# A change to a kernel

A Trainium2 kernel in Tile. Each change is traced through the code before it is run; then its result is given, and at the end why.

## The inputs

From the reference program:

~~~python
D_MODEL = 1024
BATCH = 1
SEQ = 256
DEPTH = 2
HEAD_DIM = 64
D_MIX = D_MODEL
N_HEADS_TOTAL = D_MIX // HEAD_DIM
N_HEADS_DIL = N_HEADS_TOTAL // 2
N_LRU_BLOCKS = N_HEADS_TOTAL // 4
N_HEADS_SB = N_HEADS_TOTAL // 4
W_DIL = N_HEADS_DIL * HEAD_DIM
W_LRU = N_LRU_BLOCKS * HEAD_DIM
W_SB = N_HEADS_SB * HEAD_DIM
D_IN = 4 * W_DIL + 2 * W_LRU + 4 * W_SB
ROPE_DIM = HEAD_DIM // 4
ROPE_THETA = 500000.0
DILATED_PATTERNS = ((128, 1), (512, 4), (2048, 16))
CONV_WIDTH = 4
LRU_C = 8.0
Q_BLOCK = 128
EPS = 1e-6
kernel_name = 'hybrid_dilated_rglru_stickbreaking'
_drawn_inputs = setup_inputs
def setup_inputs(seed: int = 0) -> dict:
    key = jax.random.key(seed)
    ks = jax.random.split(key, 13)
    f32 = jnp.float32
    x = jax.random.normal(ks[0], (BATCH, SEQ, D_MODEL), f32)
    norm_gain = 1.0 + 0.02 * jax.random.normal(ks[1], (DEPTH, D_MODEL), f32)
    w_in = jax.random.normal(ks[2], (DEPTH, D_MODEL, D_IN), f32) * D_MODEL ** -0.5
    conv_w = jax.random.normal(ks[3], (DEPTH, CONV_WIDTH, W_LRU), f32) * CONV_WIDTH ** -0.5
    conv_b = 0.01 * jax.random.normal(ks[4], (DEPTH, W_LRU), f32)
    gate_a_w = jax.random.normal(ks[5], (DEPTH, N_LRU_BLOCKS, HEAD_DIM, HEAD_DIM), f32) * HEAD_DIM ** -0.5
    gate_a_b = 0.01 * jax.random.normal(ks[6], (DEPTH, N_LRU_BLOCKS, HEAD_DIM), f32)
    gate_x_w = jax.random.normal(ks[7], (DEPTH, N_LRU_BLOCKS, HEAD_DIM, HEAD_DIM), f32) * HEAD_DIM ** -0.5
    gate_x_b = 0.01 * jax.random.normal(ks[8], (DEPTH, N_LRU_BLOCKS, HEAD_DIM), f32)
    u = jax.random.uniform(ks[9], (DEPTH, W_LRU), f32, minval=0.9, maxval=0.999)
    a0 = u ** (1.0 / LRU_C)
    lru_lambda = jnp.log(a0) - jnp.log1p(-a0)
    w_out = jax.random.normal(ks[10], (DEPTH, D_MIX, D_MODEL), f32) * D_MIX ** -0.5
    final_gain = 1.0 + 0.02 * jax.random.normal(ks[11], (D_MODEL,), f32)
    return {'x': x, 'norm_gain': norm_gain, 'w_in': w_in, 'conv_w': conv_w, 'conv_b': conv_b,
            'gate_a_w': gate_a_w, 'gate_a_b': gate_a_b, 'gate_x_w': gate_x_w, 'gate_x_b': gate_x_b,
            'lru_lambda': lru_lambda, 'w_out': w_out, 'final_gain': final_gain}
def setup_inputs(seed=0):
    import zlib
    import numpy as np
    out = dict(_drawn_inputs(seed))
    spreads = {}
    factors = {'norm_gain': 4.688,
     'conv_b': 3.54,
     'gate_a_b': 29.979,
     'gate_x_b': 26.581,
     'final_gain': 8.008}
    for name, (base, spread) in spreads.items():
        noise = np.random.default_rng([zlib.crc32(name.encode()), seed]).standard_normal(out[name].shape)
        drawn = base * np.exp(spread * noise) if base else spread * noise
        out[name] = __import__('jax').numpy.asarray(drawn.astype(out[name].dtype))
    for name, factor in factors.items():
        out[name] = (out[name] * factor).astype(out[name].dtype)
    return out
~~~

## The kernel

This version passes the check below. Lines that stand in the diff are not repeated here, as marked.

~~~python
from contextlib import ExitStack
import numpy as np
import concourse.bass as bass
import concourse.tile as tile
from concourse import mybir
from concourse._compat import with_exitstack
F32 = mybir.dt.float32
F32R = mybir.dt.float32r
BF16 = mybir.dt.bfloat16
AF = mybir.ActivationFunctionType
ALU = mybir.AluOpType
P = 128
S = 256
D = 1024
L = 2
NT = S // P
NK = D // P
HD = 64
NHA = 8
NHC = 4
EPS = 1e-6
# ... lines 22 to 27 stand in the diff
C_TRI = 640
C_W = 768
SM_P = 16
SM_W = 512
# ... lines 32 to 40 stand in the diff
    sb = ctx.enter_context(tc.tile_pool(name="sb", bufs=1))
    wk = ctx.enter_context(tc.tile_pool(name="wk", bufs=2))
    pp = ctx.enter_context(tc.tile_pool(name="pp", bufs=4, space=bass.MemoryType.PSUM))
    at = ctx.enter_context(tc.tile_pool(name="at", bufs=1, space=bass.MemoryType.PSUM))
    def psum(pool, tag):
        return pool.tile([P, 512], F32, name=tag, tag=tag)
    def scr(w):
        return wk.tile([P, 512], F32, name="scr", tag="scr", bufs=9)[:, 0:w]
    def dep(inst, on):
        tc.add_manual_dep(inst.ins, on.ins.name,
                          mybir.DependencyInfo(mybir.DependencyClass.NoSync, mybir.DependencyReason.DATA))
        return inst
    def table(name):
        return tc.keep_in_program_order(act.preload_act_table_set(name))
# ... lines 55 to 62 stand in the diff
        st = wst.tile([P, 2048], F32, name="st", tag="st")
        hi = wsp.tile([P, 2048], F32R, name="whi", tag="whi")
        lo = wsp.tile([P, 2048], F32R, name="wlo", tag="wlo")
        w = 2048 // parts
        for i in range(parts):
            if between:
                between(i)
            cs = slice(i * w, i * w + w)
            nc.sync.dma_start(out=st[:, cs], in_=wpack[l, c][:, cs])
            n = max(1, w // 512)
            for j in range(n):
                ss = slice(i * w + j * (w // n), i * w + (j + 1) * (w // n))
                act.activation(hi[:, ss], st[:, ss], AF.Copy)
# ... lines 76 to 94 stand in the diff
    epst = cst.tile([P, 1], F32, name="epst")
# ... lines 96 to 113 stand in the diff
        dep(act.activation(rstd, ln, AF.Exp, scale=-0.5), nl)
        return rstd
    def split_psum(ps, hi, lo):
        act.activation(hi, ps, AF.Copy)
        dve.tensor_sub(lo, ps, hi.bitcast(F32))
    def mm3(ps, lhs, rhs, n, first, last):
        lh, ll = lhs
        rh, rl = rhs
        seq = [(lh, rh), (lh, rl), (ll, rh)]
        for i, (a, b) in enumerate(seq):
            for k in range(n):
                m = pe.matmul(ps, a(k), b(k), start=first and i == 0 and k == 0, stop=last and i == 2 and k == n - 1)
                if i == 0 and k == 0:
                    f = m
        return f, m
    c8 = cst.tile([P, L * 2], F32, name="c8")
    nc8 = cst.tile([P, L * 2], F32, name="nc8")
    def log_sigmoid_lambda():
        lam = prm_t.rearrange("p l (b j) -> p (l b) j", b=2)[:, :, 7:8].rearrange("p b j -> p (b j)")
# ... lines 133 to 155 stand in the diff
    gw_t = cst.tile([P, L, SM_W], F32, name="gw_t")
    gn = cst.tile([P, D], F32, name="gn", tag="gn", bufs=2)
    gf = cst.tile([P, D], F32, name="gf", tag="gn", bufs=2)
    for l in range(L):
        prm = prm_t[:, l, :].rearrange("p (b j) -> p b j", b=2)
        gw = gw_t[:, l, :].rearrange("p (g b c) -> p g b c", g=2, b=2)
        if l > 0:
            xh = sb.tile([P, NK, S], F32R, name="xh", tag="xh")
            xl = sb.tile([P, NK, S], F32R, name="xl", tag="xl")
        yh = sb.tile([P, NK, S], F32R, name="yh", tag="yh")
        yl = sb.tile([P, NK, S], F32R, name="yl", tag="yl")
        def proj_a(ps, w, t, kb, nk, cw, first, last):
            v = [a.rearrange("p (k c) -> p k c", c=cw) for a in w]
            ts_ = slice(t * P, t * P + P)
            return mm3(ps, [lambda k, a=a: a[:, kb + k, ts_] for a in (xh, xl)],
# ... lines 171 to 177 stand in the diff
                           [lambda k, a=a: a[:, k, b * P:(b + 1) * P] for a in v],
                           [lambda k, a=a: a[:, k, :] for a in (xh, xl)], NK, True, True)
                if prev is not None:
                    dep(f, prev)
                prev = m
            return ps
# ... lines 184 to 190 stand in the diff
                for half in range(2):
                    xn = scr(512)
                    cs = slice(half * 512, half * 512 + 512)
                    dve.scalar_tensor_tensor(xn, xres[:, t, cs], rstd, gn[:, cs], ALU.mult, ALU.mult)
                    tp = at.tile([P, 512], F32, name="tr", tag="tr", bufs=1)
                    for j in range(4):
                        pe.transpose(tp[:, j * P:(j + 1) * P], xn[:, j * P:(j + 1) * P], ident)
# ... lines 198 to 204 stand in the diff
                for k in range(4):
                    for t in range(NT):
# ... lines 207 to 217 stand in the diff
            for i in range(2):
                proj_a(av_ps[1], av_w[i], 1, 4 * i, 4, 512, i == 0, i == 1)
        f, _ = proj_a(cv_ps[:, 256:512], cv_w, 1, 0, 8, 256, True, True)
        dep(f, m)
        if l == 0:
            rstd0 = [rms_stats(t) for t in range(NT)]
            rb_ps = at.tile([P, 512], F32, name="y", tag="y", bufs=1)
            for t in range(NT):
                dg = scr(P)
                dve.tensor_scalar(dg, ident, rstd0[t], None, ALU.mult)
                pe.matmul(rb_ps[:, t * P:(t + 1) * P], ones, dg, start=True, stop=True)
            dve.tensor_copy(rb, rb_ps[:, 0:S])
        va = sb.tile([P, NT, 512], F32, name="va", tag="va")
        vc = sb.tile([P, NT, 256], F32, name="vc", tag="vc")
        for t in range(NT):
            sc = rstd0[t] if l == 0 else 1.0
            act.activation(va[:, t, :], av_ps[t], AF.Copy, scale=sc)
            act.activation(vc[:, t, :], cv_ps[:, t * 256:(t + 1) * 256], AF.Copy, scale=sc)
        def scaled(dst, ps, sc=1.0):
            if l == 0:
                a, b = rows(ps)
                dve.scalar_tensor_tensor(dst, a, sc, b, ALU.mult, ALU.mult)
            else:
                act.activation(dst, v2(ps), AF.Copy, scale=sc)
        bx_ps = proj_b(CH_BX)
        bxp = sb.tile([P, 2, 259], F32, name="bxp", tag="bxp")
        dve.memset(bxp[:, :, 0:3], 0.0)
        scaled(bxp[:, :, 3:259], bx_ps)
        xc = sb.tile([P, 2, S], F32, name="xc", tag="xc")
        for b in range(2):
            dve.tensor_scalar(xc[:, b, :], bxp[:, b, 3:259], prm[:, b, 3:4], prm[:, b, 4:5], ALU.mult, ALU.add)
            for j in (2, 1, 0):
                dve.scalar_tensor_tensor(xc[:, b, :], bxp[:, b, j:j + 256], prm[:, b, j:j + 1], xc[:, b, :],
                                         ALU.mult, ALU.add)
        if l == 0:
            nc.sync.dma_start(out=gw_t, in_=gatew)
            nc.sync.dma_start(out=rp, in_=rope)
            log_sigmoid_lambda()
# ... lines 256 to 261 stand in the diff
        it = sb.tile([P, 2, S], F32, name="it", tag="it")
        th = sb.tile([P, 2, S], F32, name="th", tag="th")
        for g, dst in ((0, rt), (1, it)):
            ps = at.tile([P, 512], F32, name="s", tag="s", bufs=2)
            for b in range(2):
                pe.matmul(ps[:, b * 256:(b + 1) * 256], gw[:, g, b, :], xc[:, b, :], start=True, stop=True)
                dep(act.activation(dst[:, b, :], ps[:, b * 256:(b + 1) * 256], AF.Sigmoid,
                                   bias=prm[:, b, 5 + g:6 + g]), sig)
        for b in range(2):
            o = 2 * l + b
            dep(act.activation(th[:, b, :], rt[:, b, :], AF.Tanh, scale=nc8[:, o:o + 1]), sig)
        def silu(dst, ps):
            sg = v2(scr(512))
            src = v2(ps)
            if l == 0:
                src = v2(scr(512))
                scaled(src, ps)
            dep(act.activation(sg, src, AF.Sigmoid), sig)
            dve.tensor_mul(dst, src, sg)
        bg = sb.tile([P, 2, S], F32, name="bg", tag="bg")
        ag = sb.tile([P, 4, S], F32, name="ag", tag="ag")
        cg = sb.tile([P, 2, S], F32, name="cg", tag="cg")
        silu(bg, proj_b(CH_BG))
        for i in range(2):
            silu(ag[:, 2 * i:2 * i + 2, :], proj_b(CH_AG + i))
        silu(cg, proj_b(CH_CG))
        nl = table("natural_log_exp_and_others")
        def expo(*a, **k):
            return dep(act.activation(*a, **k), nl)
        av = sb.tile([P, 2, S], F32, name="av", tag="av")
        for b in range(2):
            o = 2 * l + b
            expo(av[:, b, :], rt[:, b, :], AF.Exp, scale=c8[:, o:o + 1])
        dve.tensor_mul(it, it, xc)
        a2 = v2(scr(512))
        dve.tensor_mul(a2, av, av)
        dve.scalar_tensor_tensor(a2, a2, 1.0, th, ALU.add, ALU.mult)
        expo(th, a2, AF.Ln, bias=tiny)
        expo(th, th, AF.Exp, scale=0.5)
        dve.tensor_mul(it, it, th)
        for b in range(2):
            dve.tensor_tensor_scan(rt[:, b, :], av[:, b, :], it[:, b, :], 0.0, ALU.mult, ALU.add)
        def emit_y(src, gate, k0, n):
            dst = v2(scr(n * S), n)
            dve.tensor_mul(dst, src, gate)
# ... lines 307 to 359 stand in the diff
            cc, ss = [tab[:, i:i + 1, :].broadcast_to([P, 2, S]) for i in range(2)]
            sw = scr(512)
            dve.stream_shuffle(sw, ps, SHUF)
            dve.tensor_mul(dst, v2(ps), cc)
            dve.tensor_mul(v2(sw), v2(sw), ss)
            dve.tensor_add(dst, dst, v2(sw))
# ... lines 366 to 409 stand in the diff
        stick_breaking()
        for i in range(2):
# ... lines 412 to 440 stand in the diff
    con = np.zeros((P, C_W), f)
    con[:, C_ID:C_ID + P] = np.eye(P, dtype=f)
    nm = np.full((P, 384), -8 * BIG, f)
    for t0, c0, n in ((0, 0, 128), (128, 128, 256)):
        d = (t0 + np.arange(P))[:, None] - np.arange(n)[None, :]
        c = (d <= 128).astype(int) + (d % 4 == 0) + (d % 16 == 0)
        c = np.where(d >= 0, c, 0)
        nm[:, c0:c0 + n] = np.where(c > 0, 8 * np.log(np.maximum(c, 1).astype(np.float64)), -8 * BIG)
    con[:, C_NM:C_NM + 384] = nm
    i = np.arange(P)
    con[:, C_CM:C_CM + P] = np.where(i[:, None] < i[None, :], 0.0, -BIG)
    con[:, C_TRI:C_TRI + P] = np.where(i[:, None] >= i[None, :], -1.0, 0.0)
    return con
def _rope_table():
    f = np.float32
    pos = np.arange(S, dtype=f)
    inv = f(500000.0) ** (-np.arange(0, 16, 2, dtype=f) / f(16))
    ang = (pos[:, None] * inv[None, :]).astype(f)
    cos, sin = np.cos(ang).T, np.sin(ang).T
    tab = np.zeros((P, 2, S), f)
    tab[:, 0] = 1.0
    for h in range(2):
        r = h * HD
        tab[r:r + 8, 0] = tab[r + 8:r + 16, 0] = cos
        tab[r:r + 8, 1] = -sin
        tab[r + 8:r + 16, 1] = sin
    return tab
def _pack_weights(w_in, w_out):
    wp = np.empty((L, NCH, P, 2048), np.float32)
    narrow = ((CH_CV, 3072), (CH_BX, 2048), (CH_BG, 2304), (CH_AG, 1536), (CH_AG + 1, 1792), (CH_CG, 3328),
              (CH_CQ, 2560), (CH_CK, 2816), (CH_AQ, 0), (CH_AQ + 1, 256), (CH_AK, 512), (CH_AK + 1, 768))
    yk = (4, 5, 6, 7, 0, 1, 2, 3)
    for l in range(L):
        wi = w_in[l].reshape(NK, P, 3584)
        for h in range(2):
            wp[l, CH_AV + h] = wi[4 * h:4 * h + 4, :, 1024:1536].transpose(1, 0, 2).reshape(P, 2048)
        for c, col in narrow:
            wp[l, c] = wi[:, :, col:col + 256].transpose(1, 0, 2).reshape(P, 2048)
        wo = w_out[l].reshape(NK, P, D)
        for h in range(2):
            for n in range(2):
                blk = np.stack([wo[k, :, n * 512:n * 512 + 512] for k in yk[4 * h:4 * h + 4]])
                wp[l, CH_O + 2 * h + n] = blk.transpose(1, 0, 2).reshape(P, 2048)
    return wp
def _pack_small(conv_w, conv_b, gate_a_w, gate_a_b, gate_x_w, gate_x_b, lru_lambda):
    pr = np.zeros((P, L, SM_P), np.float32)
    gw = np.zeros((P, L, SM_W), np.float32)
    for l in range(L):
        for b in range(2):
            r = slice(b * P, b * P + P)
            o = 8 * b
            pr[:, l, o:o + 4] = conv_w[l][:, r].T
            pr[:, l, o + 4] = conv_b[l][r]
            pr[:, l, o + 5] = gate_a_b[l].reshape(-1)[r]
            pr[:, l, o + 6] = gate_x_b[l].reshape(-1)[r]
            pr[:, l, o + 7] = lru_lambda[l][r]
            for g, w in enumerate((gate_a_w, gate_x_w)):
                c = (g * 2 + b) * P
                for j in range(2):
                    gw[j * HD:(j + 1) * HD, l, c + j * HD:c + (j + 1) * HD] = w[l, 2 * b + j]
    return pr, gw
def _arrays(x, norm_gain, w_in, conv_w, conv_b, gate_a_w, gate_a_b, gate_x_w, gate_x_b,
            lru_lambda, w_out, final_gain):
    x, norm_gain, w_in, conv_w, conv_b, gate_a_w, gate_a_b, gate_x_w, gate_x_b, lru_lambda, w_out, final_gain = [
        np.asarray(a) for a in (x, norm_gain, w_in, conv_w, conv_b, gate_a_w, gate_a_b, gate_x_w, gate_x_b,
                                lru_lambda, w_out, final_gain)]
    x2 = x.reshape(S, D)
# ... lines 508 to 519 stand in the diff
def kernel(x, norm_gain, w_in, conv_w, conv_b, gate_a_w, gate_a_b, gate_x_w, gate_x_b,
           lru_lambda, w_out, final_gain):
    import concourse.bacc as bacc
    from concourse.bass_utils import run_bass_kernel_spmd
    arrays = _arrays(x, norm_gain, w_in, conv_w, conv_b, gate_a_w, gate_a_b, gate_x_w, gate_x_b,
                     lru_lambda, w_out, final_gain)
    nc = bacc.Bacc("TRN2", target_bir_lowering=False, num_devices=1)
    args = [nc.dram_tensor(n, a.shape, F32, kind="ExternalInput").ap() for n, a in arrays.items()]
    args.append(nc.dram_tensor("out", (S, D), F32, kind="ExternalOutput").ap())
    with tile.TileContext(nc) as tc:
        trunk_kernel(tc, *args)
    r = run_bass_kernel_spmd(nc, [arrays], core_ids=[0])
    return r.results[0]["out"].reshape(1, S, D)
~~~

## The check

Each version is built for the chip and then run in the instruction-level simulator with its race detector on. The run must end, and the outputs must be finite and agree with the reference within bounds. A version can fail by a data race, a semaphore race, a deadlock, NaN or inf, wrong values, a read of memory that it has not written, or a refusal by the build. The simulator fills memory that was never written with NaN and refuses most reads of bytes that still belong to an earlier tile. Tile gives a tile its slot at its first write; tiles of one tag take their slots in the order in which the code first writes them, while other ready work may be reordered; a deadlock over slots is found when the kernel is built. The race detector takes semaphore waits and drains, with what follows from them, as order. Queue order serves between TensorE's matmuls and transposes, except in the row-tile case below; on another engine it does not order a compute instruction's write after an earlier compute instruction's read, whatever the distance. It also counts as data races, when nothing orders them, two engines on one PSUM bank and 32-partition quadrant, reads included; two matmuls from different row tiles of one tiling mode into one bank and quadrant; and two Pool instructions in which different Q7 cores both read or both write the same 16 partitions, the cores being counted from each operand's start partition. A wait on an engine's compute instruction covers its earlier compute instructions. Most reads of SBUF or PSUM bytes last written under another tensor's name are refused, padding included.

## Change 1, to the kernel above

~~~diff
--- before.py
+++ after.py
@@ -22,6 +22,7 @@
 LRU_C = 8.0
 BIG = 1e30
 NCH = 18
+AHEAD = 2
 C_ID = 0
 C_NM = 128
 C_CM = 512
@@ -32,9 +33,9 @@
 SHUF = list(range(8, 16)) + list(range(0, 8)) + list(range(16, 32))
 CH_AV, CH_CV, CH_BX, CH_BG, CH_AG, CH_CG, CH_CQ, CH_CK, CH_AQ, CH_AK, CH_O = 0, 2, 3, 4, 5, 7, 8, 9, 10, 12, 14
 @with_exitstack
-def trunk_kernel(ctx: ExitStack, tc: tile.TileContext, x, xt, wpack, prm_d, gatew, gains, gaint, consts, rope, out):
+def trunk_kernel(ctx: ExitStack, tc: tile.TileContext, x, xt, wpack, prm_d, gatew, gains, consts, rope, out):
     nc = tc.nc
-    act, dve, pe = nc.scalar, nc.vector, nc.tensor
+    act, dve, pe, gps = nc.scalar, nc.vector, nc.tensor, nc.gpsimd
     cst = ctx.enter_context(tc.tile_pool(name="cst", bufs=1))
     wst = ctx.enter_context(tc.tile_pool(name="wst", bufs=3))
     wsp = ctx.enter_context(tc.tile_pool(name="wsp", bufs=4))
@@ -55,8 +56,6 @@
     def v2(a, n=2):
         return a.rearrange("p (b t) -> p b t", b=n)
     nl = act.preload_act_table_set("natural_log_exp_and_others")
-    gt = cst.tile([P, NK], F32, name="gt")
-    nc.sync.dma_start(out=gt, in_=gaint)
     xh = sb.tile([P, NK, S], F32R, name="xh", tag="xh")
     xl = sb.tile([P, NK, S], F32R, name="xl", tag="xl")
     def load_chunk(l, c, parts=1, between=None):
@@ -76,19 +75,30 @@
                 dve.tensor_sub(lo[:, ss], st[:, ss], hi[:, ss].bitcast(F32))
         return hi, lo
     def first_x(k):
-        xg = scr(S)
+        xg = scr(S + 1)
         nc.sync.dma_start(out=xg, in_=xt[k])
-        act.activation(xh[:, k, :], xg, AF.Copy, scale=gt[:, k:k + 1])
-        dve.scalar_tensor_tensor(xl[:, k, :], xg, gt[:, k:k + 1], xh[:, k, :].bitcast(F32), ALU.mult, ALU.subtract)
-    av_w0 = [load_chunk(0, CH_AV + i, 4, lambda j, i=i: first_x(4 * i + j)) for i in range(2)]
-    early = {c: load_chunk(0, c) for c in (CH_CV, CH_BX)}
+        g = xg[:, S:S + 1]
+        act.activation(xh[:, k, :], xg[:, 0:S], AF.Copy, scale=g)
+        dve.scalar_tensor_tensor(xl[:, k, :], xg[:, 0:S], g, xh[:, k, :].bitcast(F32), ALU.mult, ALU.subtract)
+    order = [(l, c) for l in range(L) for c in range(NCH)]
+    ready = {}
+    pending = list(order)
+    def weights(l, c, ahead=AHEAD):
+        last = order.index((l, c)) + ahead
+        while pending and order.index(pending[0]) <= last:
+            i = pending.pop(0)
+            ready[i] = load_chunk(*i)
+        return ready.pop((l, c))
+    for i in range(2):
+        ready[pending.pop(0)] = load_chunk(0, CH_AV + i, 4, lambda j, i=i: first_x(4 * i + j))
+    ready[pending.pop(0)] = load_chunk(0, CH_CV)
+    ready[pending.pop(0)] = load_chunk(0, CH_BX)
     xres = cst.tile([P, NT, D], F32, name="xres")
     for t in range(NT):
         nc.sync.dma_start(out=xres[:, t, :], in_=x[t * P:(t + 1) * P, :])
     con = cst.tile([P, C_W], F32, name="con")
     ident = con[:, C_ID:C_ID + P]
     nmask = con[:, C_NM:C_NM + 384]
-    tri = con[:, C_TRI:C_TRI + P]
     nc.sync.dma_start(out=con, in_=consts)
     prm_t = cst.tile([P, L, SM_P], F32, name="prm_t")
     nc.sync.dma_start(out=prm_t, in_=prm_d)
@@ -96,18 +106,20 @@
     dve.memset(epst, EPS)
     tiny = cst.tile([P, 1], F32, name="tiny")
     dve.memset(tiny, 1e-19)
-    negones = cst.tile([P, P], F32, name="negones")
-    dve.memset(negones, -1.0)
+    trir = cst.tile([P, 2, P], F32R, name="trir")
     ones = cst.tile([P, P], F32, name="ones")
     dve.memset(ones, 1.0)
     idb = cst.tile([P, P], BF16, name="idb")
     cmb = cst.tile([P, P], BF16, name="cmb")
-    def rms_stats(t):
-        sq = wk.tile([P, 2], F32, name="sq", tag="sq", bufs=2)
-        for i in range(2):
-            act.activation(scr(512), xres[:, t, i * 512:(i + 1) * 512], AF.Square, accum_out=sq[:, i:i + 1])
+    def rms_stats(t, parts=((0, 512), (512, 512))):
+        n = len(parts)
+        sq = wk.tile([P, 3], F32, name="sq", tag="sq", bufs=2)
+        for i, (c, w) in enumerate(parts):
+            act.activation(scr(w), xres[:, t, c:c + w], AF.Square, accum_out=sq[:, i:i + 1])
         ss = wk.tile([P, 1], F32, name="ss", tag="ss", bufs=2)
         dve.tensor_add(ss, sq[:, 0:1], sq[:, 1:2])
+        if n == 3:
+            dve.tensor_add(ss, ss, sq[:, 2:3])
         ln = wk.tile([P, 1], F32, name="lnv", tag="lnv", bufs=2)
         dep(act.activation(ln, ss, AF.Ln, bias=epst, scale=1.0 / D), nl)
         rstd = wk.tile([P, 1], F32, name="rstd", tag="rstd", bufs=4)
@@ -133,23 +145,23 @@
         def tn(name):
             return wk.tile([P, L * 2], F32, name=name, tag=name, bufs=1)
         lneg, labs, e, d2, sv, s2, acc, lmin = [tn(f"ls{i}") for i in range(8)]
-        dve.tensor_scalar(lneg, lam, -1.0, None, ALU.mult)
+        gps.tensor_scalar(lneg, lam, -1.0, None, ALU.mult)
         dve.tensor_tensor(labs, lam, lneg, ALU.max)
         dep(act.activation(e, labs, AF.Exp, scale=-1.0), nl)
-        dve.tensor_scalar(d2, e, 2.0, None, ALU.add)
+        gps.tensor_scalar(d2, e, 2.0, None, ALU.add)
         dve.reciprocal(d2, d2)
-        dve.tensor_mul(sv, e, d2)
-        dve.tensor_mul(s2, sv, sv)
+        gps.tensor_mul(sv, e, d2)
+        gps.tensor_mul(s2, sv, sv)
         n = 8
-        dve.memset(acc, 2.0 / (2 * n + 1))
+        gps.memset(acc, 2.0 / (2 * n + 1))
         for j in range(n - 1, -1, -1):
-            dve.tensor_mul(acc, acc, s2)
-            dve.tensor_scalar(acc, acc, 2.0 / (2 * j + 1), None, ALU.add)
-        dve.tensor_mul(acc, acc, sv)
+            gps.tensor_mul(acc, acc, s2)
+            gps.tensor_scalar(acc, acc, 2.0 / (2 * j + 1), None, ALU.add)
+        gps.tensor_mul(acc, acc, sv)
         dve.tensor_scalar(lmin, lam, 0.0, None, ALU.min)
-        dve.tensor_sub(c8, lmin, acc)
-        dve.tensor_scalar(c8, c8, LRU_C, None, ALU.mult)
-        dve.tensor_scalar(nc8, c8, -1.0, None, ALU.mult)
+        gps.tensor_sub(c8, lmin, acc)
+        gps.tensor_scalar(c8, c8, LRU_C, None, ALU.mult)
+        gps.tensor_scalar(nc8, c8, -1.0, None, ALU.mult)
     rp = cst.tile([P, 2, S], F32, name="rp")
     rp0 = cst.tile([P, 2, S], F32, name="rp0")
     rb = cst.tile([P, S], F32, name="rb")
@@ -171,7 +183,7 @@
                        [lambda k, a=a: a[:, k, :] for a in v], nk, first, last)
         def proj_b(c):
             ps = psum(pp, "pp")
-            v = [a.rearrange("p (k c) -> p k c", c=256) for a in (early.pop(c) if c in early else load_chunk(l, c))]
+            v = [a.rearrange("p (k c) -> p k c", c=256) for a in weights(l, c)]
             prev = None
             for b in range(2):
                 f, m = mm3(ps[:, b * 256:(b + 1) * 256],
@@ -184,7 +196,7 @@
         def rows(ps, b=2):
             return v2(ps, b), rb.rearrange("p (o t) -> p o t", o=1).broadcast_to([P, b, S])
         if l == 0:
-            av_w = av_w0
+            av_w = [weights(l, CH_AV + i, 0) for i in range(2)]
         else:
             for t in range(NT):
                 rstd = rms_stats(t)
@@ -198,7 +210,7 @@
                     ks = slice(half * 4, half * 4 + 4)
                     split_psum(tp.rearrange("p (k c) -> p k c", k=4),
                                xh[:, ks, t * P:(t + 1) * P], xl[:, ks, t * P:(t + 1) * P])
-            av_w = [load_chunk(l, CH_AV + i) for i in range(2)]
+            av_w = [weights(l, CH_AV + i) for i in range(2)]
         av_ps = [psum(pp, "pp") for _ in range(NT)]
         if l == 0:
             for i in range(2):
@@ -207,11 +219,11 @@
                         v = [a.rearrange("p (k c) -> p k c", c=512)[:, k:k + 1, :].rearrange("p k c -> p (k c)")
                              for a in av_w[i]]
                         proj_a(av_ps[t], v, t, 4 * i + k, 1, 512, i + k == 0, i + k == 4)
-            cv_w = early.pop(CH_CV)
+            cv_w = weights(l, CH_CV, 0)
         else:
             for i in range(2):
                 proj_a(av_ps[0], av_w[i], 0, 4 * i, 4, 512, i == 0, i == 1)
-            cv_w = load_chunk(l, CH_CV)
+            cv_w = weights(l, CH_CV)
         cv_ps = psum(pp, "pp")
         _, m = proj_a(cv_ps[:, 0:256], cv_w, 0, 0, 8, 256, True, True)
         if l > 0:
@@ -256,6 +268,8 @@
             for i in range(2):
                 dve.tensor_mul(rp0[:, i, :], rp[:, i, :], rb)
             dve.tensor_copy(idb, ident)
+            dve.tensor_copy(trir[:, 0, :], con[:, C_TRI:C_TRI + P])
+            dve.tensor_scalar(trir[:, 1, :], ones, -1.0, None, ALU.mult)
             dve.tensor_copy(cmb, con[:, C_CM:C_CM + P])
         sig = table("sigmoid_and_others")
         rt = sb.tile([P, 2, S], F32, name="rt", tag="rt")
@@ -307,53 +321,73 @@
             act.activation(yh[:, k0:k0 + n, :], dst, AF.Copy)
             dve.tensor_sub(yl[:, k0:k0 + n, :], dst, yh[:, k0:k0 + n, :].bitcast(F32))
         emit_y(rt, bg, 0, 2)
-        def pipeline(first, second, hs):
-            hs = list(hs)
-            first(hs[0])
-            for i, h in enumerate(hs):
-                if i + 1 < len(hs):
-                    first(hs[i + 1])
-                second(h)
+        def pipeline(first, second, pairs):
+            first(pairs[0])
+            for i, p in enumerate(pairs):
+                if i + 1 < len(pairs):
+                    first(pairs[i + 1])
+                second(p)
+        def head(h):
+            return slice((h % 2) * HD, (h % 2) * HD + HD), h // 2, slice(h * HD, (h + 1) * HD)
+        def values(ya, vt, wts, p, c):
+            prev = []
+            for s0, ws, os in ((0, slice(0, 256), slice(c, c + 256)), (1, slice(256, 384), slice(c + 128, c + 256))):
+                for i, h in enumerate(p):
+                    hr, _, hs = head(h)
+                    m = pe.matmul(ya[hr, os], vt[:, s0, hs], wts[i][:, ws], start=s0 == 0, stop=s0 == 1)
+                    if len(prev) > 1:
+                        dep(m, prev[-2])
+                    prev.append(m)
+            return prev
         qc = sb.tile([P, 2, S], F32, name="qc", tag="qc")
         kc = sb.tile([P, 2, S], F32, name="kc", tag="kc")
         scaled(qc, proj_b(CH_CQ), 0.125)
         scaled(kc, proj_b(CH_CK))
         def stick_breaking():
             st = {}
-            def score(h):
-                pb, hb = (h % 2) * HD, h // 2
-                hr = slice(pb, pb + HD)
-                z = at.tile([P, 512], F32, name="s", tag="s", bufs=2)
-                z0 = pe.matmul(z[:, 0:256], kc[hr, hb, 0:128], qc[hr, hb, :], start=True, stop=True)
-                dep(pe.matmul(z[:, 256:384], kc[hr, hb, 128:256], qc[hr, hb, 128:256],
-                              start=False, stop=True, skip_group_check=True), z0)
-                for c in (0, 256):
-                    pe.matmul(z[:, c:c + 128], idb, cmb, start=False, stop=True, skip_group_check=True)
-                e = scr(384)
-                act.activation(e, z[:, 0:384], AF.Abs)
-                expo(e, e, AF.Exp, scale=-1.0)
-                expo(e, e, AF.Ln, bias=1.0)
-                sp = scr(384)
-                dve.scalar_tensor_tensor(sp, z[:, 0:384], 0.0, e, ALU.max, ALU.add)
-                st[h] = z, sp
-            def weigh(h):
-                pb, hb = (h % 2) * HD, h // 2
-                hr = slice(pb, pb + HD)
-                z, sp = st[h]
-                if h == 0:
+            def score(p):
+                zs = [at.tile([P, 512], F32, name="s", tag="s", bufs=2) for _ in p]
+                z0 = []
+                for z, h in zip(zs, p):
+                    hr, hb, _ = head(h)
+                    z0.append(pe.matmul(z[:, 0:256], kc[hr, hb, 0:128], qc[hr, hb, :], start=True, stop=True))
+                for z, h, m in zip(zs, p, z0):
+                    hr, hb, _ = head(h)
+                    dep(pe.matmul(z[:, 256:384], kc[hr, hb, 128:256], qc[hr, hb, 128:256],
+                                  start=False, stop=True, skip_group_check=True), m)
+                for z, h in zip(zs, p):
+                    for c in (0, 256):
+                        pe.matmul(z[:, c:c + 128], idb, cmb, start=False, stop=True, skip_group_check=True)
+                    e = scr(384)
+                    act.activation(e, z[:, 0:384], AF.Abs)
+                    expo(e, e, AF.Exp, scale=-1.0)
+                    expo(e, e, AF.Ln, bias=1.0)
+                    sp = scr(384)
+                    dve.scalar_tensor_tensor(sp, z[:, 0:384], 0.0, e, ALU.max, ALU.add)
+                    sh = wk.tile([P, 384], F32R, name="sh", tag="sh")
+                    sl = wk.tile([P, 384], F32R, name="sl", tag="sl")
+                    dve.tensor_copy(sh, sp)
+                    dve.tensor_sub(sl, sp, sh.bitcast(F32))
+                    st[h] = z, sh, sl
+            def weigh(p):
+                if p[0] == 0:
                     st["y"] = at.tile([P, 512], F32, name="y", tag="y", bufs=1)
-                yc = st["y"]
-                pe.matmul(z[:, 128:256], negones, sp[:, 256:384], start=False, stop=True, skip_group_check=True)
-                pe.matmul(z[:, 0:384], tri, sp, start=False, stop=True, skip_group_check=True)
-                wt = scr(384)
-                expo(wt, z[:, 0:384], AF.Exp)
-                hs = slice(h * HD, (h + 1) * HD)
-                ys = yc[hr, hb * 256:(hb + 1) * 256]
-                f = pe.matmul(ys, vc[:, 0, hs], wt[:, 0:256], start=True, stop=False)
+                wts = []
+                for h in p:
+                    z, sh, sl = st[h]
+                    for sv in (sh, sl):
+                        pe.matmul(z[:, 128:256], trir[:, 1, :], sv[:, 256:384], start=False, stop=True,
+                                  skip_group_check=True)
+                        pe.matmul(z[:, 0:384], trir[:, 0, :], sv, start=False, stop=True, skip_group_check=True)
+                    wt = scr(384)
+                    expo(wt, z[:, 0:384], AF.Exp)
+                    wts.append(wt)
+                f = values(st["y"], vc, wts, p, p[0] // 2 * 256)
                 if "m" in st:
-                    dep(f, st["m"])
-                st["m"] = dep(pe.matmul(ys[:, 128:256], vc[:, 1, hs], wt[:, 256:384], start=False, stop=True), f)
-            pipeline(score, weigh, range(NHC))
+                    for i in range(2):
+                        dep(f[i], st["m"][2 + i])
+                st["m"] = f
+            pipeline(score, weigh, [(0, 1), (2, 3)])
             emit_y(v2(st["y"]), cg, 2, 2)
         def rotate(ps, dst):
             tab = rp0 if l == 0 else rp
@@ -366,44 +400,44 @@
         halves = ((0, slice(0, 128)), (1, slice(128, 384)))
         def dilated(h0):
             st = {}
-            def score(h):
-                pb, hb = (h % 2) * HD, h // 2
-                hr = slice(pb, pb + HD)
-                s_ps = at.tile([P, 512], F32, name="s", tag="s", bufs=2)
-                pe.matmul(s_ps[:, 0:128], qT[hr, hb, 0:128], kT[hr, hb, 0:128], start=True, stop=True)
-                pe.matmul(s_ps[:, 128:384], qT[hr, hb, 128:256], kT[hr, hb, :], start=True, stop=True)
-                xs = scr(384)
-                pr = scr(384)
-                mn = wk.tile([P, 2], F32, name="mn", tag="mn", bufs=4)
-                den = wk.tile([P, 2], F32, name="den", tag="den", bufs=4)
+            def score(p):
+                sps = [at.tile([P, 512], F32, name="s", tag="s", bufs=2) for _ in p]
                 for t, cs in halves:
-                    dve.tensor_tensor_reduce(xs[:, cs], s_ps[:, cs], nmask[:, cs], -0.125, 3e38, ALU.add, ALU.min,
-                                             mn[:, t:t + 1])
-                    expo(pr[:, cs], xs[:, cs], AF.Exp, bias=mn[:, t:t + 1], scale=-1.0, accum_out=den[:, t:t + 1])
-                dve.reciprocal(den, den)
-                for t, cs in halves:
-                    dve.tensor_scalar(pr[:, cs], pr[:, cs], den[:, t:t + 1], None, ALU.mult)
-                st[h] = pr
-            def weigh(h):
-                pb, hb = (h % 2) * HD, h // 2
-                hr = slice(pb, pb + HD)
-                pr = st[h]
-                if h == h0:
+                    for s_ps, h in zip(sps, p):
+                        hr, hb, _ = head(h)
+                        pe.matmul(s_ps[:, cs], qT[hr, hb, t * P:(t + 1) * P], kT[hr, hb, 0:(t + 1) * P],
+                                  start=True, stop=True)
+                for s_ps, h in zip(sps, p):
+                    xs = scr(384)
+                    pr = scr(384)
+                    mn = wk.tile([P, 2], F32, name="mn", tag="mn", bufs=4)
+                    den = wk.tile([P, 2], F32, name="den", tag="den", bufs=4)
+                    for t, cs in halves:
+                        dve.tensor_tensor_reduce(xs[:, cs], s_ps[:, cs], nmask[:, cs], -0.125, 3e38,
+                                                 ALU.add, ALU.min, mn[:, t:t + 1])
+                        expo(pr[:, cs], xs[:, cs], AF.Exp, bias=mn[:, t:t + 1], scale=-1.0,
+                             accum_out=den[:, t:t + 1])
+                    dve.reciprocal(den, den)
+                    for t, cs in halves:
+                        dve.tensor_scalar(pr[:, cs], pr[:, cs], den[:, t:t + 1], None, ALU.mult)
+                    st[h] = pr
+            def weigh(p):
+                if p[0] == h0:
                     st["y"] = at.tile([P, 512], F32, name="y", tag="y", bufs=1)
-                ya = st["y"]
-                pt = at.tile([P, 512], F32, name="tr", tag="tr", bufs=1)
-                for j in range(3):
-                    pe.transpose(pt[:, j * P:(j + 1) * P], pr[:, j * P:(j + 1) * P], ident)
-                pts = scr(384)
-                act.activation(pts, pt[:, 0:384], AF.Copy)
-                hs = slice(h * HD, (h + 1) * HD)
-                c = (hb % 2) * 256
-                ys = ya[hr, c:c + 256]
-                f = pe.matmul(ys, va[:, 0, hs], pts[:, 0:256], start=True, stop=False)
+                wts = []
+                for h in p:
+                    pt = at.tile([P, 512], F32, name="tr", tag="tr", bufs=1)
+                    for j in range(3):
+                        pe.transpose(pt[:, j * P:(j + 1) * P], st[h][:, j * P:(j + 1) * P], ident)
+                    pts = scr(384)
+                    act.activation(pts, pt[:, 0:384], AF.Copy)
+                    wts.append(pts)
+                f = values(st["y"], va, wts, p, (p[0] - h0) // 2 * 256)
                 if "m" in st:
-                    dep(f, st["m"])
-                st["m"] = dep(pe.matmul(ys[:, 128:256], va[:, 1, hs], pts[:, 256:384], start=False, stop=True), f)
-            pipeline(score, weigh, range(h0, h0 + 4))
+                    for i in range(2):
+                        dep(f[i], st["m"][2 + i])
+                st["m"] = f
+            pipeline(score, weigh, [(h0, h0 + 1), (h0 + 2, h0 + 3)])
             emit_y(v2(st["y"]), ag[:, h0 // 2:h0 // 2 + 2, :], 4 + h0 // 2, 2)
         qT = sb.tile([P, 4, S], F32, name="qT", tag="qT")
         kT = sb.tile([P, 4, S], F32, name="kT", tag="kT")
@@ -412,29 +446,40 @@
             rotate(proj_b(CH_AQ + i), qT[:, 2 * i:2 * i + 2, :])
             rotate(proj_b(CH_AK + i), kT[:, 2 * i:2 * i + 2, :])
             dilated(4 * i)
-        def out_mm(ps, w, t, half, first, last):
+        def out_mm(ps, w, t, half, first, last, cols=slice(0, 512)):
             v = [a.rearrange("p (k c) -> p k c", c=512) for a in w]
             ts_ = slice(t * P, t * P + P)
             mm3(ps, [lambda k, a=a: a[:, 4 * half + k, ts_] for a in (yh, yl)],
-                [lambda k, a=a: a[:, k, :] for a in v], 4, first, last)
+                [lambda k, a=a: a[:, k, cols] for a in v], 4, first, last)
         o_ps = [[psum(pp, "pp") for _ in range(2)] for _ in range(NT)]
         for n2 in range(2):
-            w = load_chunk(l, CH_O + n2)
+            w = weights(l, CH_O + n2)
             for t in range(NT):
                 out_mm(o_ps[t][n2], w, t, 0, True, False)
         nc.sync.dma_start(out=gn if l == 0 else gf, in_=gains[l:l + 1, :].broadcast_to([P, D]))
-        ow = [load_chunk(l, CH_O + 2 + n2) for n2 in range(2)]
+        ow = [weights(l, CH_O + 2 + n2) for n2 in range(2)]
         for t in range(NT):
             for n2 in range(2):
-                out_mm(o_ps[t][n2], ow[n2], t, 1, False, True)
                 cs = slice(n2 * 512, n2 * 512 + 512)
-                dve.tensor_add(xres[:, t, cs], o_ps[t][n2], xres[:, t, cs])
+                if l == L - 1 and t == NT - 1 and n2 == 1:
+                    for h in range(2):
+                        hs = slice(h * 256, h * 256 + 256)
+                        out_mm(o_ps[t][n2][:, hs], ow[n2], t, 1, False, True, hs)
+                        xs_ = slice(512 + h * 256, 768 + h * 256)
+                        dve.tensor_add(xres[:, t, xs_], o_ps[t][n2][:, hs], xres[:, t, xs_])
+                else:
+                    out_mm(o_ps[t][n2], ow[n2], t, 1, False, True)
+                    dve.tensor_add(xres[:, t, cs], o_ps[t][n2], xres[:, t, cs])
     for t in range(NT):
-        rstd = rms_stats(t)
+        rstd = rms_stats(t, ((0, 512), (512, 256), (768, 256)) if t == NT - 1 else ((0, 512), (512, 512)))
         for half in range(2):
             cs = slice(half * 512, half * 512 + 512)
             ot = scr(512)
-            dve.scalar_tensor_tensor(ot, xres[:, t, cs], rstd, gf[:, cs], ALU.mult, ALU.mult)
+            dve.tensor_mul(ot, xres[:, t, cs], gf[:, cs])
+            if half == 0:
+                dve.tensor_scalar(ot, ot, rstd, None, ALU.mult)
+            else:
+                act.activation(ot, ot, AF.Copy, scale=rstd)
             nc.sync.dma_start(out=out[t * P:(t + 1) * P, cs], in_=ot)
 def _shape_constants():
     f = np.float32
@@ -508,12 +553,11 @@
     pr, gw = _pack_small(conv_w, conv_b, gate_a_w, gate_a_b, gate_x_w, gate_x_b, lru_lambda)
     return {
         "x_in": np.ascontiguousarray(x2),
-        "x_t": np.ascontiguousarray(x2.T).reshape(NK, P, S),
+        "x_t": np.concatenate([x2.T.reshape(NK, P, S), norm_gain[0].reshape(NK, P, 1)], 2),
         "w_pack": _pack_weights(w_in, w_out),
         "prm": pr,
         "gate_w": gw,
         "gains": np.concatenate([norm_gain[1:], final_gain[None]], 0),
-        "gain_t": np.ascontiguousarray(norm_gain[0].reshape(NK, P).T),
         "consts": _shape_constants(),
         "rope": _rope_table(),
     }
~~~

### Trace

1. The diff, hunk by hunk.
 - `AHEAD = 2`; the `gaint` argument goes; `gps` is named.
 - `gt` (32 bytes padded) and its DMA go. `first_x` loads `scr(S + 1)`, gain in column 256.
 - `weights` replaces `early` and `load_chunk` calls (tags `st`, `whi`, `wlo`).
 - `tri` and `negones` go; `trir` `[P, 2, P]` F32R comes.
 - `rms_stats` takes two or three parts; `sq` becomes `[P, 3]`.
 - The log-sigmoid chain moves partly to GpSimd.
 - `trir` is filled in layer 0.
 - `pipeline`, `score`, `weigh` run on head pairs; new tags `sh`, `sl`, `[P, 384]` F32R, in `wk`.
 - The last output matmul and add split into column halves; the last scaling splits between VectorE and ScalarE.
 - Host: `x_t` becomes `[NK, P, 257]`; `gain_t` goes.

2. Gains. Does `xg[:, S:S + 1]` hold the gain of row k*128+p? The host concatenates `norm_gain[0].reshape(NK, P, 1)` onto `x2.T.reshape(NK, P, S)`; k=0 carries gains 0..127, k=7 carries 896..1023. One DMA writes all 257 columns. The dictionary has nine arrays and the signature nine inputs in the same order. Closed.

3. `weights`. After the preload, `pending[0]` is (0,4). `weights(0, CH_BX)` has `last` = 5 and loads 4 and 5; `weights(0,4)` loads 6. Heads consume 10, 12, 11, 13: 10 loads through 12, 12 loads 13 and 14, 11 loads none, 13 loads 15. Chunks 11 to 14 are four live tiles in four slots, and 14 takes the slot of 10, whose matmuls are coded earlier. In layer 1, `weights(l, CH_CV)` loads chunk (1,4) while `av_w[0]` is still wanted by `av_ps[1]`; those matmuls do not need chunk 4, so they can run and release the slot. No cycle.

4. GpSimd chain. `lam`, `e`, `acc`, `c8` are SBUF tiles, so no PSUM operand reaches Pool. Every operand spans partitions 0..127, so each core keeps to its own sixteen. Tile places the waits between VectorE, ScalarE and GpSimd. Closed.

5. `trir`. Both halves are written on VectorE from `con` and `ones` in the `l == 0` block, before any coded `weigh`, under the name `trir`. It serves layer 1 too, since `cst` keeps it.

6. PSUM, pairs. In `score`, head 0 uses rows 0..63 and head 1 rows 64..127; each has its own `s` tile, hence its own bank, so two row tiles never write one bank. In `values`, K is 128 and the heads go to column tiles 0..63 and 64..127 of `ya`: different quadrants. `start` at s0=0 clears bits only in a head's quadrants, and s0=1 adds afterwards by `dep(m, prev[-2])`. The next pair's first matmuls are tied to `st["m"][2 + i]`. Sound.

7. Slots in `stick_breaking`. Calls run `score((0,1))`, `score((2,3))`, `weigh((0,1))`, `weigh((2,3))`. Tag `s` has `bufs=2`, so z0 and z1 take both slots. z2 needs z0 released, and z0's last reader is `expo(wt, z[:, 0:384], AF.Exp)` in `weigh((0,1))`. That instruction first writes `wt`, a `scr` tile coded after `e` of head 2. With first writes of one tag in code order, `wt` of head 0 follows `act.activation(e, z[:, 0:384], AF.Abs)` of head 2, which reads z2. The ring is z2, release of z0, `wt`0, `e`2, z2. Before the change, `score(1)` took the second slot and `weigh(0)` came ahead of `score(2)`, so no ring existed. This is a cycle on every schedule.

8. Space. `sh` and `sl` add 2 tags × 2 buffers × 1536 = 6144 bytes per partition, and `trir` adds 1024 against 512 for `negones` and 32 for `gt`. Does that still fit? Small tiles are counted at 32 bytes.
 - `sb`: xh, xl, yh, yl 32768; va 4096; vc 2048; bxp 2080; xc, rt, it, th, av 10240; bg, ag, cg 8192; qc, kc 4096; qT, kT 8192: 71712.
 - `wst`: 3 × 8192 = 24576.
 - `wsp`: 4 × 2 × 8192 = 65536.
 - `wk`: scr 9 × 2048 = 18432; sh, sl 6144; sq, ss, lnv, rstd, mn, den 18 × 32 = 576; ls0..7 256: 25408.
 - `cst`: xres 8192; con 3072; prm_t 128; epst, tiny 64; trir 1024; ones 512; idb, cmb 512; c8, nc8 64; gw_t 4096; gn 2 × 4096 = 8192; rp, rp0 4096; rb 1024: 30976.
 Total 218208 bytes. The Trainium skill's SBUF page gives about 208 KiB usable per partition once the 16 KiB descriptor scratch is taken: 212992. The overrun is 5216 bytes. The old sum, 218208 − 6144 − 1024 + 512 + 32 = 211584, fits by 1408, which agrees with the passing code. All five pools are opened through `ctx` and stay open for the whole kernel, so nothing is reused between them.

9. Tail. `rms_stats` with three parts adds `sq[:, 2:3]`. `sq` with two parts reads only columns 0 and 1. `ot` is scaled by `rstd` once in either half. The statistics and the scaling are correct.

10. Ranking. Two build-time faults hold on every schedule: the SBUF total in step 8 and the slot ring in step 7. Pool space must be placed before tiles can take slots, so the space refusal should be met first; the ring would remain behind it. The order of these two build-time findings is the main uncertainty. Forecast: the build refuses the kernel for lack of SBUF space.

Verdict before the run: the build refuses it (chance of passing: 4 in 100).

### Result

The version was refused by the build.

~~~text
ValueError: Not enough space for pool "wk" with 24.8125 kb per partition, max_allocated=0 in MemoryType.SB. There was 19.5625 kb per partition left
  Pool allocated at kernel.py:43
  line 574, in kernel: trunk_kernel(tc, *args)
~~~

## Why change 1 failed

Another version passed the same check. Against the failing version (the hunks that bear on the fault; 4 others are left out):

~~~diff
--- before.py
+++ after.py
@@ -23,6 +23,8 @@
 BIG = 1e30
 NCH = 18
 AHEAD = 2
+WST = 5
+SCR = 8
 C_ID = 0
 C_NM = 128
 C_CM = 512
@@ -37,7 +39,7 @@
     nc = tc.nc
     act, dve, pe, gps = nc.scalar, nc.vector, nc.tensor, nc.gpsimd
     cst = ctx.enter_context(tc.tile_pool(name="cst", bufs=1))
-    wst = ctx.enter_context(tc.tile_pool(name="wst", bufs=3))
+    wst = ctx.enter_context(tc.tile_pool(name="wst", bufs=WST))
     wsp = ctx.enter_context(tc.tile_pool(name="wsp", bufs=4))
     sb = ctx.enter_context(tc.tile_pool(name="sb", bufs=1))
     wk = ctx.enter_context(tc.tile_pool(name="wk", bufs=2))
@@ -46,7 +48,7 @@
     def psum(pool, tag):
         return pool.tile([P, 512], F32, name=tag, tag=tag)
     def scr(w):
-        return wk.tile([P, 512], F32, name="scr", tag="scr", bufs=9)[:, 0:w]
+        return wk.tile([P, 512], F32, name="scr", tag="scr", bufs=SCR)[:, 0:w]
     def dep(inst, on):
         tc.add_manual_dep(inst.ins, on.ins.name,
                           mybir.DependencyInfo(mybir.DependencyClass.NoSync, mybir.DependencyReason.DATA))
@@ -58,21 +60,19 @@
     nl = act.preload_act_table_set("natural_log_exp_and_others")
     xh = sb.tile([P, NK, S], F32R, name="xh", tag="xh")
     xl = sb.tile([P, NK, S], F32R, name="xl", tag="xl")
-    def load_chunk(l, c, parts=1, between=None):
-        st = wst.tile([P, 2048], F32, name="st", tag="st")
+    def load_chunk(l, c, parts=2, between=None):
         hi = wsp.tile([P, 2048], F32R, name="whi", tag="whi")
         lo = wsp.tile([P, 2048], F32R, name="wlo", tag="wlo")
         w = 2048 // parts
         for i in range(parts):
             if between:
                 between(i)
-            cs = slice(i * w, i * w + w)
-            nc.sync.dma_start(out=st[:, cs], in_=wpack[l, c][:, cs])
-            n = max(1, w // 512)
-            for j in range(n):
-                ss = slice(i * w + j * (w // n), i * w + (j + 1) * (w // n))
-                act.activation(hi[:, ss], st[:, ss], AF.Copy)
-                dve.tensor_sub(lo[:, ss], st[:, ss], hi[:, ss].bitcast(F32))
+            st = wst.tile([P, 1024], F32, name="st", tag="st")
+            nc.sync.dma_start(out=st[:, 0:w], in_=wpack[l, c][:, i * w:(i + 1) * w])
+            for j in range(0, w, 512):
+                ws, ss = slice(i * w + j, i * w + j + 512), slice(j, j + 512)
+                act.activation(hi[:, ws], st[:, ss], AF.Copy)
+                dve.tensor_sub(lo[:, ws], st[:, ss], hi[:, ws].bitcast(F32))
         return hi, lo
     def first_x(k):
         xg = scr(S + 1)
@@ -166,8 +167,7 @@
     rp0 = cst.tile([P, 2, S], F32, name="rp0")
     rb = cst.tile([P, S], F32, name="rb")
     gw_t = cst.tile([P, L, SM_W], F32, name="gw_t")
-    gn = cst.tile([P, D], F32, name="gn", tag="gn", bufs=2)
-    gf = cst.tile([P, D], F32, name="gf", tag="gn", bufs=2)
+    gn = cst.tile([P, D], F32, name="gn", tag="gn")
     for l in range(L):
         prm = prm_t[:, l, :].rearrange("p (b j) -> p b j", b=2)
         gw = gw_t[:, l, :].rearrange("p (g b c) -> p g b c", g=2, b=2)
@@ -364,8 +364,8 @@
                     expo(e, e, AF.Ln, bias=1.0)
                     sp = scr(384)
                     dve.scalar_tensor_tensor(sp, z[:, 0:384], 0.0, e, ALU.max, ALU.add)
-                    sh = wk.tile([P, 384], F32R, name="sh", tag="sh")
-                    sl = wk.tile([P, 384], F32R, name="sl", tag="sl")
+                    sh = wk.tile([P, 384], F32R, name="sh", tag="sh", bufs=3)
+                    sl = wk.tile([P, 384], F32R, name="sl", tag="sl", bufs=3)
                     dve.tensor_copy(sh, sp)
                     dve.tensor_sub(sl, sp, sh.bitcast(F32))
                     st[h] = z, sh, sl
@@ -446,16 +450,18 @@
             rotate(proj_b(CH_AQ + i), qT[:, 2 * i:2 * i + 2, :])
             rotate(proj_b(CH_AK + i), kT[:, 2 * i:2 * i + 2, :])
             dilated(4 * i)
-        def out_mm(ps, w, t, half, first, last, cols=slice(0, 512)):
+        def out_mm(ps, w, t, half, first, last, cols=slice(0, 512), skip=False):
             v = [a.rearrange("p (k c) -> p k c", c=512) for a in w]
             ts_ = slice(t * P, t * P + P)
             mm3(ps, [lambda k, a=a: a[:, 4 * half + k, ts_] for a in (yh, yl)],
-                [lambda k, a=a: a[:, k, cols] for a in v], 4, first, last)
+                [lambda k, a=a: a[:, k, cols] for a in v], 4, first, last, skip)
         o_ps = [[psum(pp, "pp") for _ in range(2)] for _ in range(NT)]
         for n2 in range(2):
             w = weights(l, CH_O + n2)
             for t in range(NT):
-                out_mm(o_ps[t][n2], w, t, 0, True, False)
+                out_mm(o_ps[t][n2], w, t, 0, True, l == L - 1 and t == NT - 1 and n2 == 1)
+        if l > 0:
+            gf = cst.tile([P, D], F32, name="gf", tag="gn")
         nc.sync.dma_start(out=gn if l == 0 else gf, in_=gains[l:l + 1, :].broadcast_to([P, D]))
         ow = [weights(l, CH_O + 2 + n2) for n2 in range(2)]
         for t in range(NT):
~~~

The message reports that pool `wk` asks 24.8125 kb per partition where 19.5625 kb is left. Recounted from the code, `wk` holds 9 × 2048 for `scr`, 2 × 2 × 1536 for `sh` and `sl`, 18 × 32 for the small statistics tiles and 8 × 32 for `ls0` to `ls7`: 25408 bytes, exactly 24.8125 kb. What is left is 20032 bytes, so the overrun is 5376.

The new tiles cause it. `sh` and `sl` add 6144 to `wk`, and `trir` adds 1024 to `cst` against 544 freed by `negones` and `gt`. Without them, 20512 bytes would be left for a `wk` of 19264, which fits; that is what protected the passing kernel's unchanged `bufs=9`, `bufs=3` and two-slot `gn`.

The repair shrinks real demand: five `st` tiles of 4096 replace three of 8192 (−4096), `SCR = 8` saves 2048, and `gn` in one slot with `gf` created later saves 4096. `bufs=3` on `sh` and `sl` gives back 3072. The net is −7168, leaving 1792 bytes spare: a cure, with `load_chunk` filling `st` in parts of at most 1024 columns.

The deciding rule, that each pool must fit in what the earlier pools leave, comes from the message.

On a chip. The build refuses this version, so no program exists and nothing reaches a chip.

The trace in hindsight. The forecast was right. Step 8 decided it, and its `wk` sum, 25408, matches the message exactly. Two figures are false. Step 2: "The dictionary has nine arrays"; it has eight, and the ninth signature name is `out`. Step 8: "The overrun is 5216 bytes"; the message gives 25408 − 20032 = 5376. So 160 bytes are held that the step's sums do not show, and its margin of 1408 for the passing code becomes 1248; the printed lines do not say where they sit.

Step 10's order rested on a guess about the builder, which the result bears out. Step 7's slot ring is not run. A version that passes must avoid it, but the hunks printed here do not show how.

To carry over. When a change adds tiles to a multi-buffered pool in a nearly full SBUF, sum tags × buffers × padded bytes over every open pool before judging anything else.
